# A change to a kernel

A Trainium2 kernel in Tile. Each change is traced through the code before it is run; then its result is given, and at the end why.

## The inputs

From the reference program:

~~~python
D_MODEL = 1024
BATCH = 1
SEQ = 2048
DEPTH = 1
DEC_BATCH = 1
DEC_SEQ = 64
PAST_LEN = 512
CHUNK = 64
D_MIX = D_MODEL
SSM_WIDTH = D_MIX // 2
SSM_GROUP = 16
SSM_GROUPS = SSM_WIDTH // SSM_GROUP
SSM_STATE = 64
SSM_BLOCK = 128
ATTN_WIDTH = D_MIX - SSM_WIDTH
HEAD_DIM = 64
N_HEADS = ATTN_WIDTH // HEAD_DIM
Q_BLOCK = 128
ATTN_SCALE = HEAD_DIM ** -0.5
NORM_EPS = 1e-6
IN_WIDTH = 2 * SSM_WIDTH + 4 * ATTN_WIDTH + N_HEADS
IN_SPLITS = [SSM_WIDTH, 2 * SSM_WIDTH, 2 * SSM_WIDTH + ATTN_WIDTH, 2 * SSM_WIDTH + 2 * ATTN_WIDTH,
             2 * SSM_WIDTH + 3 * ATTN_WIDTH, 2 * SSM_WIDTH + 4 * ATTN_WIDTH]
kernel_name = 'hymba_s5_fox_stream_step'
~~~

The reference program's inputs, by name, type and shape:

~~~text
x_prompt: float32 [1, 2048, 1024]
x_sample: float32 [1, 64, 1024]
cache_k: float32 [1, 1, 512, 8, 64]
cache_v: float32 [1, 1, 512, 8, 64]
cache_logf: float32 [1, 1, 512, 8]
state_ssm_re: float32 [1, 1, 32, 64]
state_ssm_im: float32 [1, 1, 32, 64]
c_prompt: float32 [1, 1024]
c_sample: float32 [1, 1024]
w_ada: float32 [1, 1024, 3072]
b_ada: float32 [1, 3072]
norm_g: float32 [1, 1024]
w_in: float32 [1, 1024, 3080]
b_f: float32 [1, 8]
q_norm_g: float32 [1, 64]
k_norm_g: float32 [1, 64]
ssm_log_dt: float32 [1, 32]
ssm_a_re: float32 [1, 32, 64]
ssm_a_im: float32 [1, 32, 64]
ssm_b_re: float32 [1, 32, 64, 16]
ssm_b_im: float32 [1, 32, 64, 16]
ssm_c_re: float32 [1, 32, 16, 64]
ssm_c_im: float32 [1, 32, 16, 64]
ssm_d: float32 [1, 32, 16]
w_glu: float32 [1, 512, 512]
b_glu: float32 [1, 512]
w_out: float32 [1, 1024, 1024]
~~~

## The kernel

This version passes the check below. Parts that the changes do not touch are left out, as marked.

~~~python
import math
from contextlib import ExitStack, contextmanager
from types import SimpleNamespace
import concourse.bass as bass
import concourse.tile as tile
from concourse import mybir
F32 = mybir.dt.float32
F32R = mybir.dt.float32r
BF16 = mybir.dt.bfloat16
AF = mybir.ActivationFunctionType
ALU = mybir.AluOpType
AX = mybir.AxisListType
PSUM = bass.MemoryType.PSUM
DRAM = bass.MemoryType.DRAM
P = 128
D = 1024
KT = D // P
# ... lines 18 to 21 left out
G = 32
# ... lines 23 to 25 left out
H = 8
# ... lines 27 to 63 left out
        self.bufs = bufs
# ... lines 65 to 99 left out
    def tile(self, shape, dtype, name=None, tag=None, bufs=None):
        n = math.prod(shape[1:]) * (2 if dtype == BF16 else 4)
        key = tag or name
        if key not in self.rings:
            self.ring(key, -(-n // 32) * 32, bufs or self.bufs)
        size, i, slots, made = self.rings[key]
        self.rings[key][1] += 1
        assert n <= size
        at = slots[i % len(slots)]
        if (at, n, dtype) not in made:
            made[at, n, dtype] = self.nc.alloc_sbuf_tensor_at(
                "%s_%d_%d" % (key, at, len(made)), [P, math.prod(shape[1:])], dtype, offset=SBUF + at).ap()
        return shaped(made[at, n, dtype], shape, dtype)
# ... lines 113 to 133 left out
class Banks:
    def __init__(self, mem, *banks):
        self.banks = [mem[b] for b in banks]
    def tile(self, shape, dtype, name=None, tag=None):
        t = self.hold()
        self.free(t)
        return shaped(t[:, :math.prod(shape[1:])], shape, dtype)
    def hold(self):
        return self.banks.pop(0)
    def free(self, t):
        self.banks.append(t)
# ... lines 145 to 153 left out
def Step(tc, a, o, ctx):
    nc = tc.nc
    nosync = mybir.DependencyInfo(mybir.DependencyClass.NoSync, mybir.DependencyReason.DATA)
    S, PL = nc.scalar, nc.gpsimd
    V, PE = Chain(tc, nc.vector, nosync), Chain(tc, nc.tensor, nosync)
    def pool(name, bufs=1, space=None, es=ctx, **kw):
# ... lines 160 to 165 left out
        PL.tensor_tensor(out, x, y, op=op)
# ... lines 167 to 201 left out
    psum = banks(ctx, "bank", 2)
    ident = cst.tile([P, P], F32, name="ident")
    PL.memset(ident, 0.0)
    PL.affine_select(out=ident, in_=ident, compare_op=ALU.not_equal, fill=1.0, base=0,
                     pattern=[[-1, P]], channel_multiplier=1)
# ... lines 207 to 212 left out
    PL.affine_select(out=triu, in_=triu, compare_op=ALU.is_ge, fill=0.0, base=0,
                     pattern=[[1, P]], channel_multiplier=-1)
# ... lines 215 to 218 left out
    PL.affine_select(out=rj, in_=rj, compare_op=ALU.not_equal, fill=1.0, base=64,
                     pattern=[[-1, P]], channel_multiplier=1)
    PL.affine_select(out=rj, in_=rj, compare_op=ALU.not_equal, fill=-1.0, base=-64,
                     pattern=[[-1, P]], channel_multiplier=1)
# ... lines 223 to 230 left out
    def masks():
        tmp = Region(nc, R_MASK)
        for i, (low, row) in enumerate(((True, 0), (False, None), (True, None), (False, 63))):
            x = tmp.tile([P, 2, P], F32, name="sel")
            V.memset(x, 0.0)
            for h in range(2):
                PL.affine_select(out=x[:, h], in_=x[:, h], compare_op=ALU.not_equal, fill=1.0,
                                 base=-64 * h - (0 if low else -64), pattern=[[-1, P]], channel_multiplier=1)
                if row is not None:
                    y = x[:, h, :64] if low else x[:, h, 64:]
                    PL.affine_select(out=y, in_=y, compare_op=ALU.not_equal, fill=0.0, base=-64 * h - row,
                                     pattern=[[0, 64]], channel_multiplier=1)
                    y = x[:, h, 64:] if low else x[:, h, :64]
                    PL.affine_select(out=y, in_=y, compare_op=ALU.not_equal, fill=1.0, base=-64 * h - row,
                                     pattern=[[0, 64]], channel_multiplier=1)
                V.tensor_copy(sel[i][64 * h:64 * h + 64], x[64 * h:64 * h + 64, h])
        for i, sign in enumerate((1, 1, -1, -1)):
            x = tmp.tile([P, 2, 64], F32, name="tri")
            V.memset(x, 0.0)
            for h in range(2):
                PL.affine_select(out=x[:, h], in_=x[:, h], compare_op=ALU.is_ge, fill=NEG, base=64 * h * sign,
                                 pattern=[[sign, 64]], channel_multiplier=-sign)
                if i in (0, 3):
                    PL.affine_select(out=x[:, h], in_=x[:, h], compare_op=ALU.not_equal, fill=NEG,
# ... lines 255 to 261 left out
    gsc = cst.tile([P, KT, 2], F32, name="gsc")
    shf = cst.tile([P, KT, 2], F32, name="shf")
    hbg = cst.tile([P, 4], F32, name="hbg")
    lf = cst.tile([P, 17, H], F32, name="lf")
    V.memset(lf, 0.0)
    cm = cst.tile([P, H, 21], F32, name="cm")
    def split(x, hi, lo, eh=None, el=None, keep=False):
        eh = eh or S
        if eh is V:
            V.tensor_copy(hi, x)
        else:
            i = S.copy(hi, x)
            if keep:
                tc.keep_in_program_order(i)
        if el is V:
            V.tensor_tensor(lo, x, hi, op=ALU.subtract)
        else:
            padd(lo, x, hi, ALU.subtract)
    def rsq(out, ss, n):
        V.tensor_scalar(out, ss, 1.0 / n, EPS, op0=ALU.mult, op1=ALU.add)
        PL.tensor_tensor(out, out, bc(mhalf[:out.shape[0]], list(out.shape)), op=ALU.pow)
    def table(name, *funcs):
        seen = [i for i in nc.cur_bb.bb.instructions if isinstance(i, mybir.InstActivation) and i.func in funcs]
        load = S.preload_act_table_set(name)
        for i in seen:
            tc.add_manual_dep(load.ins, i.name, nosync)
        tables.append(load.ins)
# ... lines 289 to 302 left out
    def mm3(ps, ah, al, bh, bl, first, last):
        PE.matmul(ps, ah, bh, start=first, stop=False)
        PE.matmul(ps, ah, bl, start=False, stop=False)
        PE.matmul(ps, al, bh, start=False, stop=last)
    return SimpleNamespace(**locals())
class Ada:
    def __init__(self, e):
        nc, V, S, PL, PE, a = e.nc, e.V, e.S, e.PL, e.PE, e.a
        self.e = e
# ... lines 312 to 318 stand in the diff
        nc, V, PL, a, sb = e.nc, e.V, e.PL, e.a, self.sb
        self.fetch(2, 0)
        rows = self.rows = sb.tile([P, P], F32, name="rows")
        V.memset(rows, 0.0)
        nc.sync.dma_start(rows[0:8], a["c_prompt"].rearrange("o (k p) -> (o k) p", p=P))
        nc.sync.dma_start(rows[8:16], a["c_sample"].rearrange("o (k p) -> (o k) p", p=P))
        nc.sync.dma_start(rows[16:24], a["norm_g"].rearrange("o (k p) -> (o k) p", p=P))
# ... lines 326 to 329 left out
        self.fetch(2, 1)
        self.cT = sb.tile([P, KT, 32], F32, name="cT")
        V.memset(self.cT, 0.0)
        self.sT = sb.tile([P, KT, 32], F32, name="sT")
        V.memset(self.sT, 0.0)
        self.sel = sb.tile([P, 32], F32, name="sel")
        V.memset(self.sel, 0.0)
        for j in range(4):
            PL.affine_select(out=self.sel, in_=self.sel, compare_op=ALU.not_equal, fill=1.0, base=-32 * j,
                             pattern=[[-1, 32]], channel_multiplier=1)
    def begin(self):
        e = self.e
        V, sb = e.V, self.sb
        pt = self.ps.tile([P, 512], F32, name="pt")
        e.PE.transpose(pt[:, :P], self.rows, e.ident)
        V.tensor_copy(e.mcol, pt[:, :52])
        V.tensor_scalar(e.hbg, e.mcol[:, 48:52], 0.5, None, op0=ALU.mult)
        th = sb.tile([P, 16], F32, name="th")
        e.S.activation(th, e.mcol[:, 0:16], AF.Tanh, scale=0.5)
        sg = sb.tile([P, 16], F32, name="sg")
        V.tensor_scalar(sg, th, 0.5, 0.5, op0=ALU.mult, op1=ALU.add)
        for s in range(2):
            V.tensor_tensor(self.cT[:, :, s], e.mcol[:, 8 * s:8 * s + 8], sg[:, 8 * s:8 * s + 8], op=ALU.mult)
    def fetch(self, n, *halves):
        e = self.e
        if n not in self.w:
            self.w[n] = (self.scales if n in (2, 3) else self.wp).tile([P, KT, 512], F32, name="wada")
        w = self.w[n]
        for k2 in halves or range(2):
            x = e.nc.sync.dma_start(w[:, 4 * k2:4 * k2 + 4], e.w_ada[512 * k2:512 * k2 + 512, n * 512:n * 512 + 512]
                                    .rearrange("(k p) c -> p k c", p=P))
            if n > 3:
                e.tc.keep_in_program_order(x)
        return w
    def steps(self, n):
        w = self.fetch(n)
        yield
        for r in range(2):
            self.half(n, w, self.cT, r)
        self.copy(n)
        if n > 3:
            yield
        self.apply(n)
    def half(self, n, w, lhs, r):
        if not r:
            self.pm[n] = self.ps.tile([P, 512], F32, name="pm")
        c = w[0].shape[-1] if isinstance(w, list) else 512
        for j in range(4):
            k = 4 * r + j
            x = w[r][:, j] if isinstance(w, list) else w[:, k]
            self.e.PE.matmul(self.pm[n][32 * j:32 * j + 32, :c], lhs[:, k], x, start=(r == 0), stop=(r == 1),
                             skip_group_check=True)
    def copy(self, n, c=512):
        self.ms[n] = self.sb.tile([P, 512], F32, name="ms", bufs=2)
        self.e.S.copy(self.ms[n][:, :c], self.pm[n][:, :c])
    def columns(self, n, c):
        pt = self.ps.tile([P, 512], F32, name="pt")
# ... lines 387 to 389 left out
    def apply(self, n):
        e = self.e
        V = e.V
        if n > 3:
            pt = self.ps.tile([P, 512], F32, name="pt")
            e.PE.matmul(pt[:32], self.sel, self.ms[n], start=True, stop=True)
            gt = self.sb.tile([2, 512], F32, name="gt", bufs=2)
            cs = slice((n - 4) * 512, (n - 3) * 512)
            V.tensor_tensor(gt, pt[:2], self.brow[:, cs], op=ALU.add)
            e.nc.sync.dma_start(e.gt_d[:, cs], gt)
            return
        mt = self.columns(n, 4)
        k = slice(4 * (n % 2), 4 * (n % 2) + 4)
        if n < 2:
            V.tensor_tensor(e.shf[:, k], mt, e.bc(e.mcol[:, 24:32][:, k].unsqueeze(2), [P, 4, 2]), op=ALU.add)
            V.tensor_copy(self.sT[:, k, 0:1], e.shf[:, k, 0:1])
        else:
            V.tensor_tensor(e.gsc[:, k], mt, e.bc(e.mcol[:, 32:40][:, k].unsqueeze(2), [P, 4, 2]), op=ALU.add)
            V.scalar_tensor_tensor(e.gsc[:, k], e.gsc[:, k], 1.0, e.bc(e.mcol[:, 16:24][:, k].unsqueeze(2), [P, 4, 2]),
                                   op0=ALU.add, op1=ALU.mult)
    def bias(self, n, w):
        w.bias = self.sb.tile([P, 2, 2], F32, name="ub", bufs=2)
        self.e.V.tensor_copy(w.bias, self.columns(n, 2))
    def shifted(self, w):
        for r in range(2):
            self.half("u", w.raw, self.sT, r)
        self.copy("u", 256)
        self.bias("u", w)
class InProj:
    def __init__(self, e):
        self.e = e
        self.ht = Region(e.nc)
        self.hs = ([0, 512], [36, 512]), ([16, 640], [52, 576])
        self.dec = Region(e.nc, (70, 72), bufs=1)
        self.wp = Region(e.nc, R_WP)
        self.xp = Region(e.nc, R_X, (R_S5U[1] - 4, R_S5U[1]))
        self.ev = Region(e.nc, R_EV, bufs=2)
        self.ev.ring("th", 2048, 2)
        self.hf = Region(e.nc, R_HF, bufs=16)
        self.xs = Region(e.nc, *R_XS, bufs=4)
        self.ps = Banks(e.psum, 1, 2, 3)
        self.h = {}
        self.normed = {}
        self.puts = []
# ... lines 434 to 439 left out
    def parts(self, g):
        return tuple(self.ht.at("h%d" % i, 1024 * at, [P, KT, w], F32R) for i, (at, w) in enumerate(self.hs[g % 2]))
    def load(self, g, i0):
        e = self.e
        xs = self.normed[g, i0] = []
        for i, r, s in self.tiles(g)[i0:i0 + 2]:
            x = (self.xs if g == 1 else self.xp).tile([P, D], F32, tag="x", name="x", bufs=4)
            e.nc.sync.dma_start(x[:r], e.rows(e.x_s if s else e.x_p, i))
            xs.append((x, r))
    def scale(self, g, i0, keep=False):
        e = self.e
        for x, r in self.normed[g, i0]:
            sq = self.xp.tile([P, D], BF16, tag="sq", name="sq")
            ss = self.xp.tile([P, 1], F32, tag="ss", name="ss", bufs=4)
            q = e.S.activation(sq[:r], x[:r], AF.Square, accum_out=ss[:r])
            if keep:
                e.tc.keep_in_program_order(q)
            e.rsq(ss[:r], ss[:r], D)
            e.V.tensor_scalar(x[:r], x[:r], ss[:r], None, op0=ALU.mult)
    def norm(self, g, steps=False):
        e = self.e
        nc, V, S, PL, PE = e.nc, e.V, e.S, e.PL, e.PE
        self.h[g] = hi, lo = self.parts(g)
        ts = self.tiles(g)
        for i0 in range(0, len(ts), 2):
            s = ts[i0][2]
            if not steps:
                self.scale(g, i0)
            xs = self.normed.pop((g, i0))
            c0 = P * i0
            w = sum(r for _, r in xs)
            for k in range(0, KT, 2):
                pt = self.pst.tile([P, 2, 256], F32, tag="tr", name="tr")
                for k2 in range(2):
                    c = 0
                    for x, r in xs:
                        PE.transpose(pt[:, k2, c:c + r], x[:r, (k + k2) * P:(k + k2) * P + P], e.ident[:r, :r])
                        c += r
                hf = self.xp.tile([P, 2, 256], F32, tag="hf", name="hf", bufs=2)
                for k2 in range(2):
                    S.activation(hf[:, k2, :w], pt[:, k2, :w], AF.Identity, scale=e.gsc[:, k + k2, s:s + 1],
                                 bias=e.shf[:, k + k2, s:s + 1])
                e.split(hf[:, :, :w], hi[:, k:k + 2, c0:c0 + w], lo[:, k:k + 2, c0:c0 + w], eh=V, el=V)
                if s:
                    V.tensor_copy(hi[:, k:k + 2, c0 + w:c0 + 2 * w], lo[:, k:k + 2, c0:c0 + w])
                yield
    def put(self):
        for d, hi, lo in self.puts:
            hf = self.hf.tile([P, 2, 256], F32, name="hs")
            self.e.padd(hf, hi, lo)
            self.e.tc.keep_in_program_order(self.e.nc.sync.dma_start(d, hf))
    def get(self, g):
        e = self.e
        hi, lo = self.h[g] = self.parts(g)
        for k in range(0, KT, 4):
            for i in range(2):
                e.nc.sync.dma_start(lo.bitcast(F32)[:, k:k + 4, 256 * i:256 * i + 256], e.h_d[g][:, i, k:k + 4])
        for k in range(KT):
            h, x, b = hi[:, k, :512], lo[:, k, :512], e.shf[:, k, 0:1]
            e.S.activation(h, x.bitcast(F32), AF.Identity, bias=b)
            e.V.scalar_tensor_tensor(x, x.bitcast(F32), b, h, op0=ALU.add, op1=ALU.subtract)
    def fetch(self, *cs):
        w = SimpleNamespace(st=[], hi=[], lo=[], n=sum(n for _, n in cs), bias=None)
        for k0 in range(0, KT, 4):
            st = self.wp.tile([P, 4, 264], F32, tag="wst", name="wst", bufs=2)
            off = 0
            for c, n in cs:
                self.e.nc.sync.dma_start(st[:, :, off:off + n],
                                         self.e.w_in[P * k0:P * k0 + 512, c:c + n].rearrange("(k p) c -> p k c", p=P))
                off += n
            w.st.append(st)
        return w
    def half(self, w, c):
        w = w or SimpleNamespace(st=[], hi=[], lo=[], n=256, bias=None)
        k0 = len(w.st)
        st = self.xp.tile([P, 4, 256], F32, tag="x", name="wx", bufs=4) if c else self.wp.tile(
            [P, 4, 264], F32, tag="wst", name="wst", bufs=2)[:, :, :256]
        self.e.nc.sync.dma_start(st, self.e.w_in[512 * k0:512 * k0 + 512, c:c + 256].rearrange("(k p) c -> p k c", p=P))
        w.st.append(st)
        w.raw = w.st
        return w
    def part(self, w):
        k = len(w.hi)
        st = w.st[k // 4]
        h, l = (self.wp.tile([P, 2, 264], F32R, tag="w" + x, name="w" + x, bufs=5) for x in ("hi", "lo"))
        self.e.split(st[:, k % 4:k % 4 + 2, :w.n], h[:, :, :w.n], l[:, :, :w.n], el=self.e.V)
        w.hi += [h[:, 0], h[:, 1]]
        w.lo += [l[:, 0], l[:, 1]]
# ... lines 528 to 531 left out
    def blocks(self, kind, row, gs, w):
        for g in gs:
# ... lines 534 to 538 left out
            else:
                for i, tile in enumerate(self.tiles(g)):
                    yield 1, g, self.natural(kind, row, g, i, tile, w)
    def channels(self, kind, row, cs, g, t0, n, w):
        e = self.e
        hi, lo = self.h[g]
        t, m = 2 * g + t0 // NCH, n // NCH
        pm = self.ps.tile([P, 512], F32, tag="mm", name="mm")
        for k in range(KT):
            e.mm3(pm[:, :n], w.hi[k][:, cs], w.lo[k][:, cs], hi[:, k, t0:t0 + n], lo[:, k, t0:t0 + n], k == 0, k == KT - 1)
# ... lines 549 to 554 left out
        if kind == "u":
            self.plus(x[:, :256], pm[:, :256], w.bias[:, cs.start // P, 0:1] if g < 2 else None)
            e.nc.sync.dma_start(e.u_d[TC - 1 - t, row:row + P, :NCH], x[:, :256])
            if n > 256:
                e.S.copy(x[:, 256:n].rearrange("p (t c) -> p t c", t=TC)[:, ::-1],
# ... lines 560 to 563 left out
        e.act(x[:, :n], pm[:, :n], AF.Tanh, scale=0.5)
# ... lines 565 to 569 left out
    def natural(self, kind, c0, g, i, tile, w):
        e = self.e
        V, S, PE = e.V, e.S, e.PE
        hi, lo = self.h[g]
# ... lines 574 to 577 left out
        cs = slice(i * P, i * P + r)
        for k in range(KT):
            if s == 0:
                e.mm3(pm[:r, :n], hi[:, k, cs], lo[:, k, cs], w.hi[k][:, :n], w.lo[k][:, :n], k == 0, k == KT - 1)
            else:
                for j, x in enumerate((w.hi[k], w.lo[k])):
                    PE.matmul(pm[:, :n], hi[:, k, 512:640], x[:, :n], start=k == j == 0, stop=k == KT - 1 and j == 1)
            if k % 2:
                yield
        if s:
            both = self.dec.tile([P, 264], F32, name="both")
            S.copy(both[:r, :n], pm[r:, :n])
            V.tensor_tensor(both[:r, :n], both[:r, :n], pm[:r, :n], op=ALU.add)
            pm = both
        S.copy(t[:r], pm[:r, :256])
        if n > 256:
            f = e.lf[:r, 16 if s else 8 * (nr % 2) + nr // 2]
            S.copy(f, pm[:r, 256:264])
# ... lines 596 to 610 left out
    def plus(self, out, x, bias):
        if bias is None:
            self.e.S.copy(out, x)
        else:
            self.e.S.activation(out, x, AF.Identity, bias=bias)
    def first(self, ad):
        e = self.e
        V, S = e.V, e.S
        PAIRS = [(g, i0) for g in range(2) for i0 in (0, 2)]
        for g in range(2):
            self.h[g] = self.parts(g)
        self.load(0, 0)
# ... lines 623 to 632 stand in the diff
        sums, pts = {}, {}
        def squares(n):
            for j, (x, _) in enumerate(xs[n]):
                ss = sums[n, j] = self.xp.tile([P, 1], F32, tag="ss", name="ss", bufs=4)
                if j:
                    sq = self.xp.tile([P, D], BF16, tag="hf", name="sqv", bufs=2)
# ... lines 639 to 654 stand in the diff
            pt, ks, cs = pts[n, p], slice(2 * p, 2 * p + 2), slice(P * i0, P * i0 + 256)
            hi, lo = (x[:, ks, cs] for x in self.h[g])
            for k2 in range(2):
                sc = e.gsc[:, 2 * p + k2, 0:1]
                S.activation(hi[:, k2], pt[:, k2], AF.Identity, scale=sc)
                V.scalar_tensor_tensor(lo[:, k2], pt[:, k2], sc, hi[:, k2], op0=ALU.mult, op1=ALU.subtract)
# ... lines 661 to 666 stand in the diff
            ts = slice(P * i0, P * i0 + 256)
# ... lines 668 to 674 stand in the diff
        def wada(n, r):
            ad.half(n, ad.w[n], ad.cT, r)
            if r:
                ad.copy(n)
        def evict(*ns):
            for n in ns:
                g, i0 = PAIRS[n]
                for c in range(2):
                    x = self.ev.tile([P, 256], F32, tag="ev", name="ue", bufs=4)
                    self.plus(x, acc(n, c), w.bias[:, c, 0:1])
                    e.nc.sync.dma_start(e.u_d[TC - 1 - 2 * g - i0 // 2, P * c:P * c + P, :NCH], x)
        squares(0)
        scale(0)
        ad.begin()
        T(0, 0)
        T(0, 1)
        wada(2, 0)
        wada(2, 1)
        ad.apply(2)
        for p in range(2):
# ... lines 695 to 757 stand in the diff
    def line(self, stretches, side, w):
        share = 0
        for j, (kind, base, row, gs, rate, after) in enumerate(stretches):
            nw = None
            bs = list(self.blocks(kind, row, gs, w))
            at = 0
            more = j + 1 < len(stretches)
            while at < len(bs):
                first = not at and kind != "z"
                now = bs[at:at + (2 if first or more and at == len(bs) - 2 else 1)]
                g = now[-1][1]
                each = sum(size for size, _, _ in now) * (rate[g] if isinstance(rate, dict) else rate) / (KT // 2)
                turns = [[0, 0], [0, 1], [1, 1], [0, 1]] if first else [list(range(len(now)))] * (KT // 2)
                for k, turn in enumerate(turns):
# ... lines 772 to 774 left out
                    if k < KT // 2 - 1:
                        share = self.aside(side, share)
                if at == 0 and more:
                    nw = self.fetch(*self.columns(*stretches[j + 1][:2]))
                at += len(now)
                with self.e.tc.high_priority():
                    for _, _, b in now:
                        next(b, None)
                    if nw and not nw.hi and max(2, len(bs) - 5) <= at <= len(bs) - 2:
                        self.part(nw)
                    if nw and at == len(bs):
                        while len(nw.hi) < KT:
                            self.part(nw)
                    for _, _, b in now if kind in "kq" else ():
# ... lines 789 to 792 left out
                with self.e.tc.high_priority():
                    for _, _, b in now:
                        for _ in b:
                            pass
            w = nw
# ... lines 798 to 807 left out
    def logs(self):
        e = self.e
        nc, V, S, sb, lf = e.nc, e.V, e.S, self.ev, e.lf
        e.table("natural_log_exp_and_others", AF.Tanh, AF.Gelu_apprx_tanh)
        ab = sb.tile([P, 17, H], F32, tag="lab", name="lab", bufs=1)
        e.act(ab, lf, AF.Abs)
        e.act(ab, ab, AF.Exp, scale=-1.0)
        e.act(ab, ab, AF.Ln, bias=1.0)
        e.table("gelu_apprx_tanh_and_others", AF.Exp, AF.Ln, AF.Abs)
        V.scalar_tensor_tensor(lf, lf, 0.0, ab, op0=ALU.min, op1=ALU.subtract)
# ... lines 818 to 821 left out
        cl = self.cl = sb.tile([P, 5, H], F32, tag="cl", name="cl", bufs=1)
# ... lines 823 to 825 left out
    def logf(self, ps):
        e = self.e
        V, PE, sb = e.V, e.PE, self.ev
        for src, n, c0 in ((e.lf, 16, 0), (self.cl, 5, 16)):
            yield
            w = n * H
# ... lines 832 to 834 left out
            pt = ps.tile([P, 512], F32, name="pt")
            PE.matmul(pt[:, :w], e.ones, sv, start=True, stop=True)
            off = sb.tile([P, 16, H], F32, tag="off", name="off", bufs=1)
# ... lines 838 to 845 left out
class S5:
# ... lines 847 to 852 left out
        self.ps = self.pst = Banks(e.psum, 5, 6, 7, 0, 4)
        self.us = {}
    def setup(self):
        e = self.e
        nc, V, S, PL, PE, a = e.nc, e.V, e.S, e.PL, e.PE, e.a
# ... lines 858 to 889 left out
        pt = self.pst.tile([P, 512], F32, tag="tr", name="tr")
# ... lines 891 to 899 left out
        def ts(out, x, s1, s2=None, op0=ALU.mult, op1=ALU.add):
# ... lines 901 to 909 left out
        e.act(self.r8, lam, AF.Exp, scale=float(TC))
# ... lines 911 to 914 left out
        ts(kk, kk, 12582912.0, op0=ALU.add)
# ... lines 916 to 941 left out
        e.act(hs, ang, AF.Sin, scale=0.5)
        e.table("gelu_apprx_tanh_and_others", AF.Sin)
        yield
        cs = tl("cs", [G])
# ... lines 946 to 1049 left out
    def consts(self, s):
        e = self.e
        nc, V, S, PL, PE = e.nc, e.V, e.S, e.PL, e.PE
# ... lines 1053 to 1059 left out
        tc, ts = (p.tile(sh, F32, tag="tmp", name="tmp", bufs=1) for p in (wk, self.up))
# ... lines 1061 to 1066 left out
        V.tensor_tensor(tc, ai, bi, op=ALU.mult)
        V.tensor_tensor(cv, ar, br, op=ALU.mult)
# ... lines 1069 to 1078 left out
        V.tensor_tensor(cv, cv, tc, op=ALU.subtract)
# ... lines 1080 to 1091 left out
        pt = self.pst.tile([P, 512], F32, tag="tr", name="tr")
# ... lines 1093 to 1097 left out
        pt = self.pst.tile([P, 512], F32, tag="tr", name="tr")
# ... lines 1099 to 1120 left out
    def load(self, s):
        us = self.us[s] = self.up.tile([P, GS, CW], F32, name="us", bufs=3)
        for g in range(GS):
            self.e.nc.sync.dma_start(us[:, g], self.group(self.e.u_d, GS * s + g))
    def run(self, s):
        e = self.e
        nc, V, S, PL, PE = e.nc, e.V, e.S, e.PL, e.PE
# ... lines 1128 to 1135 left out
        ps = []
# ... lines 1137 to 1177 left out
        V.tensor_tensor(aa, aa, bb, op=ALU.add)
        self.f[s] = us, aa
    def outs(self, s):
        e = self.e
        nc, V, S, PL, PE = e.nc, e.V, e.S, e.PL, e.PE
# ... lines 1183 to 1195 left out
        for _ in range(5):
# ... lines 1197 to 1220 left out
    def final(self):
        e = self.e
        nc, V, S, PL, PE = e.nc, e.V, e.S, e.PL, e.PE
# ... lines 1224 to 1228 left out
        pt = self.pst.tile([P, 512], F32, tag="tr", name="tr")
# ... lines 1230 to 1236 left out
class Attn:
# ... lines 1238 to 1269 left out
    def bias(self, ps):
        e = self.e
        nc, V, S, PE = e.nc, e.V, e.S, e.PE
        tmp = Region(e.nc, R_GLU)
        one = tmp.tile([P, 8], F32, name="one")
        V.memset(one, 1.0)
        cx = tmp.tile([P, 21, P], F32R, name="cx")
        e.PL.memset(cx.bitcast(F32), 0.0)
        ct = tmp.tile([P, 2, P], F32, name="ct")
        cf = e.cm.rearrange("p h t -> p (h t)")
        pt = ps.tile([P, 512], F32, tag="tr", name="tr")
        PE.transpose(pt[:, :P], cf[:, :P], e.ident)
        PE.transpose(pt[:21 * H - P, P:2 * P], cf[:, P:], e.ident)
        V.tensor_copy(ct[:, 0], pt[:, :P])
        V.tensor_copy(ct[:21 * H - P, 1], pt[:21 * H - P, P:2 * P])
        rows = e.cb_d.rearrange("h (t p) -> (h t) p", p=P)
        nc.sync.dma_start(rows[:P], ct[:, 0])
        nc.sync.dma_start(rows[P:], ct[:21 * H - P, 1])
        yield
        for h in range(2):
            V.tensor_copy(cx[:, :, 64 * h], e.bc(one[:, 0:1], [P, 21]))
            c = e.cm.rearrange("p (a b) t -> p t a b", b=2)[:, :, :, h]
            hi, lo = (cx[:, :, 64 * h + 1:64 * h + 9].rearrange("p t (a b) -> p t a b", b=2)[:, :, :, i] for i in range(2))
            V.tensor_copy(hi, c)
            V.tensor_tensor(lo, c, hi, op=ALU.subtract)
        for t in range(0, 21, 4):
            yield
            n = min(4, 21 - t)
            pt = ps.tile([P, 512], F32R, tag="tr", name="trr")
            for i in range(n):
                PE.transpose(pt[:, i * P:i * P + P], cx[:, t + i], e.identr)
            w = min(512, 20 * P + DEC - t * P)
            S.copy(self.kb[:, t * P:t * P + w], pt[:, :w])
        for hp, ms in enumerate(self.mq):
            for n, m in ms.items():
                e.PL.memset(m.bitcast(F32), 0.0)
                for h in range(2):
                    V.tensor_copy(m[:, :, 64 * h + 2 * hp + 1:64 * h + 2 * hp + 3],
                                  one[:, :2 * n].rearrange("p (t c) -> p t c", t=n))
# ... lines 1309 to 1328 left out
    def load(self):
        e = self.e
        nc = e.nc
        if not self.todo or len(self.loaded) == 4:
            return
        what, hp, kind = self.todo[0]
        if what == "k":
            new = kind == "n"
            if not self.can("kw" if new else "ks", 2):
                return
            nt, rows = (1, DEC) if new else (4, P)
            w = nt * rows
            t0 = 20 if new else 16 if kind == "c" else 4 * kind
            last = self.last(hp, kind)
            c = slice(hp * P, hp * P + P)
            kn = self.mem.tile([P, 4, P], F32, tag="kn", name="kn")
            if new:
                nc.sync.dma_start(kn[:rows, 0], e.k_s[:, c])
            else:
                kd, r0 = (e.ck, 0) if kind == "c" else (e.k_p, 512 * kind)
                nc.sync.dma_start(kn, kd[r0:r0 + 512, c].rearrange("(t p) c -> p t c", p=P))
            hi, lo = (self.claim([P, w], "kw" if new else "ks", last) for _ in range(2))
            self.kv[hp, kind] = hi, lo, self.kb[:, t0 * P:], nt, rows, kind
        else:
            if not self.can("qs", 2):
                return
            i = hp
            hp, qt = self.order[i]
            nt, rows = (4, P) if qt < 4 else (1, P)
            c = slice(hp * P, hp * P + P)
            kn = self.mem.tile([P, 4, P], F32, tag="kn", name="kn")
            if qt < 4:
                nc.sync.dma_start(kn, e.q_d[512 * qt:512 * qt + 512, c].rearrange("(t p) c -> p t c", p=P))
            else:
                nc.sync.dma_start(kn[:64, 0], e.q_d[SEQ:NT, c])
                nc.sync.dma_start(kn[64:128, 0], e.q_d[SEQ:NT, c])
            hi, lo = (self.claim([P, 512], "qs", i) for _ in range(2))
            self.q[i] = hi, lo
        self.loaded.append((self.unit, self.todo.pop(0), kn, nt, rows, hi, lo))
# ... lines 1368 to 1393 left out
        ps = self.twin()
# ... lines 1395 to 1398 left out
    def evict(self):
        for x in self.evicts:
            self.lows.append(x())
        self.evicts = []
# ... lines 1403 to 1406 left out
    def turned(self, late, to=None):
        e = self.e
        if self.smq and (late or self.smq[0][0] < self.unit) and self.can("sm", 1):
            _, i, nt = self.smq.pop(0)
# ... lines 1411 to 1414 left out
            def evict():
                e.S.copy(sm[:73, :nt * P], pt[:73, :nt * P])
                self.ready[i] = sm
                return lambda: None
            return evict
        _, (what, i, _), x, nt, rows, hi, lo = self.loaded.pop(0)
        pt = self.f.tile([P, 512], F32, tag="tr", name="tr") if to is None else to
# ... lines 1422 to 1424 left out
        def evict():
            e.S.copy(hi[:, :w], pt[:, :w])
            if what == "q":
                self.qat[i] = self.unit
            return lambda: e.V.tensor_tensor(lo[:, :w], pt[:, :w], hi[:, :w], op=ALU.subtract)
# ... lines 1430 to 1451 left out
    def maxima(self):
        e = self.e
        V = e.V
# ... lines 1455 to 1472 left out
        ts = slice(t * P, t * P + P)
        n = (t + 1) * P if kind == qt else (kt - 1) * P + rows
        ps = self.twin()
# ... lines 1476 to 1531 left out
    def scores(self, tile, kd, t):
        e = self.e
        V, PL = e.V, e.PL
# ... lines 1535 to 1541 left out
        ps = self.twin()
# ... lines 1543 to 1556 left out
    def add(self, tile, i, p, rows, c0, n):
# ... lines 1558 to 1563 left out
        else:
            x = tile.acc
            if i == 1:
                tile.acc = self.mem.tile([P, 2, 512], F32, tag="acc", name="acc")
# ... lines 1568 to 1614 left out
    def sums(self, tile):
        e = self.e
        n, nq = tile.nz, tile.nq
        pt = self.f.tile([P, 512], F32, tag="tr", name="sum") if tile.qt < 4 else e.psum[0][:, P:2 * P]
# ... lines 1619 to 1642 left out
    def run(self, out):
# ... lines 1644 to 1651 left out
        e.V.strict = True
# ... lines 1653 to 1661 left out
        for at, unit in enumerate(units):
# ... lines 1663 to 1672 left out
            for i, blocks, first, last in unit:
# ... lines 1674 to 1680 left out
                tiles[i] = SimpleNamespace(hp=hp, qt=qt, nq=nq, nz=nz, z=z, q=self.q[i] + (self.ready[i],),
                                           acc=None, n=0, nb=4 * qt + 4, rest=[],
# ... lines 1683 to 1764 left out
        for _ in range(16):
# ... lines 1766 to 1772 left out
        e.V.strict = False
        return weights
class Glu:
# ... lines 1776 to 1790 left out
        for _ in range(3):
# ... lines 1792 to 1801 left out
    def load(self, b):
        if b < self.steps:
            t, j = divmod(b, 2)
            y = self.y[b] = self.wk.tile([P, 2, CW], F32, name="yt", bufs=6)
            self.e.nc.sync.dma_start(y, self.e.ys_d[t, 256 * j:256 * j + 256].rearrange("(k p) c -> p k c", p=P))
# ... lines 1807 to 1811 left out
    def part(self, b):
        if b < self.steps:
            hl = self.yt[b] = [self.wk.tile([P, 2, CW], F32R, name="y" + i, bufs=4) for i in "hl"]
            self.e.split(self.y[b], *hl)
    def mm(self, b):
# ... lines 1817 to 1823 left out
        for c in range(2):
            pg = self.ps.tile([P, CW], F32)
            cs = slice((2 * j + c) * P, (2 * j + c + 1) * P)
# ... lines 1827 to 1832 left out
        e.V.tensor_tensor(x, x, self.z[b], op=ALU.mult)
        e.nc.sync.dma_start(e.ms_d[256 * j:256 * j + 256, t].rearrange("(k p) c -> p k c", p=P), x)
class Out:
# ... lines 1836 to 1841 left out
        self.b, self.a, self.x, self.acc, self.tmp, self.gate = {}, {}, {}, {}, {}, {}
        self.d, self.raw = [], []
# ... lines 1844 to 1859 left out
        e.tc.keep_in_program_order(e.V.tensor_tensor(b22, b22, b12, op=ALU.subtract))
        e.padd(b12, b12, b11, ALU.subtract)
        e.V.tensor_tensor(t2, b22, b11, op=ALU.add)
# ... lines 1863 to 1868 left out
    def fetch(self, t, k, to=None):
        self.b[t, k] = to or tuple(self.mem.tile([P, 512], F32R, name="%s%s%d" % (x, t, k)) for x in "hl")
        for i in range(2):
            self.e.nc.sync.dma_start(self.b[t, k][i].bitcast(F32), self.e.t_d[t][k, i])
    def weights(self):
# ... lines 1874 to 1882 left out
        def part():
            st, key = late.pop(0)
            h, l = (mem.tile([P, 512], F32R, name="o%s%s%d" % ((x,) + key)) for x in "hl")
            e.tc.keep_in_program_order(e.S.copy(h, st))
            low = lambda: e.V.tensor_tensor(l, st, h, op=ALU.subtract)
            low() if self.idle() else self.lows.append(low)
            self.b[key] = h, l
# ... lines 1890 to 1962 left out
    def load(self, p, *js):
        for j in js or (0, 1):
            m = self.mem.tile([P, 4, 2 * P], F32, tag="m%d" % j, name="m%d" % j)
            self.e.nc.sync.dma_start(m, (self.e.ms_d, self.e.ma_d)[j][:, p, :NCH].rearrange("(k p) c -> p k c", p=P))
            self.a.update({(p, "a%d%d" % (i + 1, j + 1)): m[:, :, P * i:P * i + P] for i in range(2)})
# ... lines 1968 to 1979 left out
    def split(self, p, *names, keep=False):
        for name in names:
            hi, lo = (self.mem.tile([P, 4, P], F32R, tag="m" + x + name, name="m" + x) for x in "hl")
            self.e.split(self.a[p, name], hi, lo, el=self.e.V, keep=keep)
            self.a[p, name] = hi, lo
    def multiply(self, acc, a, b, first=True):
        ah, al = a
        for k in range(4):
            bh, bl = self.b[b, k]
            for q, (lhs, rhs) in enumerate(((ah, bh), (ah, bl), (al, bh))):
                self.e.PE.matmul(acc, lhs[:, k], rhs, start=first and k == q == 0, stop=k == 3 and q == 2,
                                 skip_group_check=True)
    def temp(self):
        return self.mem.tile([P, 512], F32, tag="ot", name="ot")
    def product(self, p, n):
        e = self.e
        S, V = e.S, e.V
# ... lines 1997 to 2000 left out
        acc = self.acc[p, bank]
# ... lines 2002 to 2043 left out
    def decode(self, n):
        e = self.e
        acc = self.ps.hold()
# ... lines 2047 to 2051 left out
        e.V.tensor_tensor(v[:DEC], v[:DEC], acc[:DEC], op=ALU.add)
        self.ps.free(acc)
        self.finish(16, n, v)
    def plain(self, i, n, j):
        if not j:
            self.acc[i, n] = self.ps.hold()
        acc = self.acc[i, n]
        self.multiply(acc, self.a[0, "a%d%d" % (i + 1, j + 1)], "b%d%d" % (j + 1, n + 1), j == 0)
        if j:
            self.finish(i, n, self.temp(), acc)
            self.ps.free(acc)
    def run(self, weights):
# ... lines 2064 to 2071 left out
        for _ in weights:
            pass
        self.load(2)
# ... lines 2075 to 2077 left out
        self.fetch("t3", 3, [self.mem.at("late", x, [P, 512], F32R) for x in self.mem.rings["ost"][2][:2]])
        for i, n in ((0, 1), (1, 1), (0, 0), (1, 0)):
            self.plain(i, n, 0)
        for k in range(4):
            self.fetch("t4", k, self.b["b12", k])
# ... lines 2083 to 2095 left out
        for p in range(1, 8):
# ... lines 2097 to 2115 left out
            if q:
                self.split(q, "s3", "a12")
                if q < 7:
                    self.load(q + 1)
# ... lines 2120 to 2123 left out
            self.product(p, 3)
            self.product(p, 4)
def body(tc, a, o):
    with ExitStack() as top:
        e = Step(tc, a, o, top)
        low = top.enter_context(ExitStack())
        fixed = e.psum
# ... lines 2131 to 2137 stand in the diff
            w = ip.first(ad)
        ip.put()
        e.params()
        out = Out(e)
        s5_setup = s5.setup()
        made = []
        def second():
            ip.load(2, 0)
            ip.load(2, 2)
            yield
            for i0 in (0, 2):
                ip.scale(2, i0, True)
                yield
            gates = [ad.steps(n) for n in (4, 5)]
            yield
            for n, _ in enumerate(ip.norm(2, True)):
                if n % 4 == 3:
                    ip.load(3, n // 4 * 2)
                yield
            ip.scale(3, 0, True)
            yield
            yield
            ip.scale(3, 2, True)
            yield
            for n, _ in enumerate(ip.norm(3, True)):
                if n == 3:
                    ip.load(3, 4)
                    for x in gates:
                        next(x)
                if n == 6:
                    ip.scale(3, 4, True)
# ... lines 2169 to 2172 left out
            for x in gates:
                for _ in x:
# ... lines 2175 to 2179 left out
        def rest():
            yield from second()
            ip.ev.rings["th"][2].append(int(1024 * R_TH))
            yield from s5_setup
            c = 0
            for n, _ in enumerate(s5.sets()):
                if n % 10 == 5 and ip.forget == 1:
                    ip.forget = n
                    ip.logs()
# ... lines 2189 to 2199 left out
            yield from ip.logf(s5.ps)
            made.append(Attn(e))
            yield
            yield from made[0].bias(s5.ps)
# ... lines 2204 to 2206 left out
        e.PE.strict = True
        ts = [("u", 256, 256, (0, 1, 2), {0: 1, 1: 2, 2: 2}, None),
              ("u", 0, 0, (2, 3), {2: 2.5, 3: 4}, None), ("u", 256, 256, (3,), 4, None)]
        for half in ((2, 3), (0, 1)):
            for i, (kind, base, row) in enumerate(ip.PARTS):
                after = (lambda g: ip.get(g - 2)) if half[0] and i == 9 else None
                if not half[0] and not i:
                    after = ip.began
                ts.append((kind, base, row, half, {"v": 2, "z": 1.5}.get(kind, 1), after))
        ip.line(ts, side, w)
        n = 0
        for _ in side:
# ... lines 2219 to 2223 left out
        e.psum = fixed
# ... lines 2225 to 2232 left out
        e.PE.strict = False
        out.ps = Banks(e.banks(top, "last", 6) + e.psum, *range(8))
# ... lines 2235 to 2258 left out
~~~

## The check

Each version is built for the chip and then run in the instruction-level simulator with its race detector on. The run must end, and the outputs must be finite and agree with the reference within bounds. A version can fail by a data race, a semaphore race, a deadlock, NaN or inf, wrong values, a read of memory that it has not written, or a refusal by the build. The simulator fills memory that was never written with NaN and refuses most reads of bytes that still belong to an earlier tile. Tile gives a tile its slot at its first write; tiles of one tag take their slots in the order in which the code first writes them, while other ready work may be reordered; a deadlock over slots is found when the kernel is built.

## Change 1, to the kernel above

~~~diff
--- before.py
+++ after.py
@@ -312,7 +312,7 @@
         self.sb = sb = Region(e.nc, R_S5C)
         self.scales = Region(e.nc, (18, 36), (54, 72), bufs=2)
         self.wp = Region(e.nc, (R_S5K[0], R_S5U[1] - 4), bufs=2)
-        self.ps = Banks(e.psum, 6, 7)
+        self.ps = Banks(e.psum, 7)
         self.w, self.pm, self.ms = {}, {}, {}
     def start(self):
         e = self.e
@@ -623,10 +623,10 @@
         ad.start()
         w = self.half(None, 0)
         self.load(0, 2)
+        self.load(1, 0)
+        self.load(1, 2)
         ad.fetch(3)
         self.half(w, 0)
-        self.load(1, 0)
-        self.load(1, 2)
         ad.fetch(0)
         ad.fetch(1)
         xs = [self.normed.pop(x) for x in PAIRS]
@@ -639,16 +639,16 @@
                     V.tensor_tensor_reduce(sq, x, x, 1.0, 0.0, ALU.mult, ALU.add, accum_out=ss)
                 else:
                     S.activation(self.xp.tile([P, D], BF16, tag="sq", name="sq"), x, AF.Square, accum_out=ss)
-            for j in (1, 0):
+            for j in range(2):
                 e.rsq(sums[n, j], sums[n, j], D)
         def scale(n):
-            for j in (1, 0):
+            for j, eng in enumerate((e.PL, V)):
                 x = xs[n][j][0]
-                V.tensor_scalar(x, x, sums[n, j], None, op0=ALU.mult)
+                eng.tensor_scalar(x, x, sums[n, j], None, op0=ALU.mult)
         def T(n, p):
             pt = pts[n, p] = self.pst.tile([P, 2, 256], F32, tag="tr", name="tr")
             for k2 in range(2):
-                for j in (1, 0):
+                for j in range(2):
                     e.PE.transpose(pt[:, k2, P * j:P * j + P], xs[n][j][0][:, (2 * p + k2) * P:(2 * p + k2) * P + P], e.ident)
         def H(n, p):
             g, i0 = PAIRS[n]
@@ -661,6 +661,10 @@
             self.puts.append((e.h_d[g][:, i0 // 2, ks], hi, lo))
         def acc(n, c):
             return e.psum[((1, 2), (3, 5))[n % 2][c]][:, 256 * (n // 2):256 * (n // 2) + 256]
+        for n in range(4):
+            for c in range(2):
+                e.PE.matmul(acc(n, c), e.ident, ad.sT.rearrange("p k c -> p (k c)"), start=True, stop=False,
+                            skip_group_check=True)
         def M(n, p, cols=(0, 1)):
             g, i0 = PAIRS[n]
             hi, lo = self.h[g]
@@ -668,7 +672,9 @@
             for c in cols:
                 cs = slice(P * c, P * c + P)
                 for k in (2 * p, 2 * p + 1):
-                    e.mm3(acc(n, c), w.hi[k][:, cs], w.lo[k][:, cs], hi[:, k, ts], lo[:, k, ts], k == 0, k == KT - 1)
+                    for a, b in ((w.hi, hi), (w.hi, lo), (w.lo, hi)):
+                        e.PE.matmul(acc(n, c), a[k][:, cs], b[:, k, ts], start=False, stop=k == KT - 1 and a is w.lo,
+                                    skip_group_check=True)
         def TH(n, p):
             T(n, p)
             H(n, p)
@@ -695,63 +701,66 @@
             self.part(w)
         H(0, 0)
         H(0, 1)
+        squares(1)
         M(0, 0)
-        squares(1)
         M(0, 1)
         scale(1)
+        squares(2)
+        T(1, 0)
+        H(1, 0)
+        scale(2)
+        T(1, 1)
+        H(1, 1)
+        M(1, 0)
+        squares(3)
+        T(2, 0)
+        H(2, 0)
+        M(1, 1)
+        scale(3)
+        T(2, 1)
+        H(2, 1)
+        M(2, 0)
         wada(3, 0)
-        TH(1, 0)
-        TH(1, 1)
+        T(3, 0)
+        H(3, 0)
+        M(2, 1)
+        T(3, 1)
         wada(3, 1)
-        M(1, 0, (0,))
+        H(3, 1)
+        M(3, 0)
         T(0, 2)
         ad.apply(3)
-        M(1, 0, (1,))
+        M(3, 1)
         T(0, 3)
-        M(1, 1)
-        self.part(w)
-        H(0, 2)
-        self.part(w)
-        H(0, 3)
-        squares(2)
-        M(0, 2)
-        TH(1, 2)
-        M(0, 3)
-        TH(1, 3)
-        scale(2)
-        M(1, 2)
-        TH(2, 0)
-        M(1, 3)
-        TH(2, 1)
-        squares(3)
+        for p in (2, 3):
+            self.part(w)
+            H(0, p)
         nw = self.half(self.half(None, 256), 256)
-        for p, x in enumerate(((2, 2), (2, 3), (3, 0), (3, 1))):
-            M(2, p)
-            TH(*x)
-            if p < 2:
-                wada(0, p)
-            if p == 1:
-                scale(3)
-            if p == 2:
-                ad.apply(0)
-                wada(1, 0)
-        wada(1, 1)
-        M(3, 0)
-        TH(3, 2)
-        self.part(nw)
-        ad.apply(1)
-        M(3, 1)
-        TH(3, 3)
-        for r in range(2):
-            ad.half("u", w.raw, ad.sT, r)
-        ad.copy("u", 256)
-        self.part(nw)
-        M(3, 2)
-        ad.bias("u", w)
-        evict(0, 2)
-        self.part(nw)
-        M(3, 3)
-        self.part(nw)
+        for n in range(4):
+            for p in (2, 3):
+                M(n, p)
+                if n < 3:
+                    T(n + 1, p)
+                    H(n + 1, p)
+                if n == 0:
+                    wada(0, p - 2)
+                if (n, p) == (1, 2):
+                    ad.apply(0)
+                    wada(1, 0)
+                if (n, p) == (1, 3):
+                    wada(1, 1)
+                    self.part(nw)
+                if (n, p) == (2, 2):
+                    ad.apply(1)
+                if (n, p) == (2, 3):
+                    for r in range(2):
+                        ad.half("u", w.raw, ad.sT, r)
+                    ad.copy("u", 256)
+                if (n, p) == (3, 2):
+                    ad.bias("u", w)
+                    evict(0, 2)
+        for _ in range(3):
+            self.part(nw)
         evict(1, 3)
         ad.shifted(nw)
         return nw
@@ -2131,7 +2140,7 @@
         e.psum = e.banks(low, "low", 6) + fixed
         ip = InProj(e)
         s5 = S5(e)
-        ip.pst = Banks(e.psum, 0, 4)
+        ip.pst = Banks(e.psum, 0, 4, 6)
         ad = Ada(e)
         e.masks()
         with e.ordered():
~~~

### Trace

**1. Hunks in order.**
- `Ada.ps` goes from banks 6, 7 to bank 7 only.
- `first`: both `self.load(1, …)` calls move ahead of `ad.fetch(3)` and the second `self.half(w, 0)`.
- `squares`, `scale`, `T`: j now runs 0, 1; row tile 0 is scaled on `e.PL`, row tile 1 on V.
- New matmuls of `e.ident` by `ad.sT` into each `acc(n, c)`, `start=True`.
- `M`: three matmuls with `start=False` replace `mm3`.
- The main schedule is rewritten: p = 0, 1 for all four pairs, then p = 2, 3. `wada(3, ·)` now follows H of pairs 1 and 2.
- `ip.pst` goes from banks 0, 4 to 0, 4, 6.

**2. One bank for `Ada`.** Could a `pt` land on a `pm` that is still accumulating? `tile` pops and re-appends the only bank, so every tile is bank 7. For n = 2: `wada(2, 0)`, `wada(2, 1)` (which ends in `ad.copy`), then `apply(2)` takes `pt`. For n = 3: between `wada(3, 0)` and `wada(3, 1)` stand only H, M and T calls, on other banks. n = 0: `wada(0, 0)` and `wada(0, 1)` follow M(0,2) and M(0,3), and `apply(0)` follows M(1,2). n = 1: halves after M(1,2) and M(1,3), `apply(1)` after M(2,2). "u": both halves and the copy after M(2,3), `bias` after M(3,2). Gates 4 and 5: `steps` runs both halves and the copy with no yield between them. No pm is clobbered.

**3. Load order.** g = 1 loads go to `self.xs`, four slots, four tiles. g = 0 takes the four "x" slots of `xp`. `nw = self.half(self.half(None, 256), 256)` takes "x" slots 0 and 1, pair 0's tiles. Their last reads are T(0,2) and T(0,3), both earlier in the code. Nothing is lost there.

**4. Scaling.** `sums` has 4 slots, two per pair: `squares(2)` reuses pair 0's after `scale(0)`, and `squares(3)` reuses pair 1's after `scale(1)`. `e.PL.tensor_scalar` works on fp32 SBUF with a [P,1] scalar, so GpSimd meets no PSUM operand.

**5. The zeroing matmuls.** `acc` puts pairs 0 and 2 in banks 1 and 2, and pairs 1 and 3 in banks 3 and 5, at columns 0:256 and 256:512. Does the second `start=True` spoil the first half? The Trainium skill's PSUM page says that such a matmul clears the bits of the whole bank but leaves the data. After n = 2, bank 1 columns 0:256 have clear bits and columns 256:512 have set bits over zeros. M(0,0)'s first matmul overwrites and sets; later ones add. M(2,0) adds onto zero. Both halves come out right, and nothing afterwards sets start in these banks before `evict`. `sT` is 8·32 = 256 columns, zeroed in `ad.start()`, and first changed by `apply(0)`, much later in the code. This holds.

**6. Transposes.** `pst` rotates 0, 4, 6: T(0,0) bank 0, T(0,1) bank 4, T(1,0) bank 6, T(1,1) bank 0 after H(0,0). At the other double, T(0,2) gets 6 and T(0,3) gets 0, with H(3,1) having read bank 4. There are never more than two outstanding.

**7. Weight parts.** `whi`/`wlo` have 5 slots. w fills 0..3, and the first `part(nw)` takes slot 4. The other three take slots 0..2 after M(3,3), the last reader of w. No conflict.

**8. What H of g = 1 overwrites.** `H(2, 0)` now stands before `wada(3, 0)`. Do the h tiles share bytes with the ada weights? `parts(1)` uses `([16, 640], [52, 576])` with `1024 * at`: hi occupies 16K to 36K with 2560 bytes per k; lo occupies 52K to 70K with 2304 bytes per k. `self.scales = Region(e.nc, (18, 36), (54, 72), bufs=2)` holds w[2] and w[3], 8·512·4 = 16 KiB each, one per range. `(70, 72)` for `dec`, just past lo's end, shows the same KiB unit. So these are the same bytes, and only program order keeps them apart.

**9. Old order against new order.** Before: `wada(3, 0)`, TH(1,0), TH(1,1), `wada(3, 1)`, and pair 2's TH only much later. Every read of w[3] preceded the first write of h[1]. After: `T(2, 0)`, `H(2, 0)`, `M(1, 1)`, `scale(3)`, `T(2, 1)`, `H(2, 1)`, `M(2, 0)`, and only then `wada(3, 0)`. w[2] is safe, being consumed before H(0,0).

**10. Bytes.** Take w[3] in the second range from 54K. H(2,0) writes lo for k = 0, 1, columns 0:256. For k = 1 that is 52K+2304 to 52K+3328, which is offsets 256 to 1280 of w[3]: row tile k = 0, columns 64 to 319. H(2,1) writes k = 2 at 52K+4608 to 52K+5632, offsets 2560 to 3584 (w[3] k = 1, columns 128 to 383), and k = 3 at offsets 4864 to 5888 (w[3] k = 2, columns 192 to 447).

The ring placement code is left out, so the other placements need a test. Were the slot at the top of its range, 56K to 72K, k = 2 of lo (56.5K to 57.5K) would still hit. Were w[3] in the first range, hi k = 2 at 16K+5120 = 21K to 22K lies inside both 18K to 34K and 20K to 36K. Every placement overlaps.

**11. Is w[3] fetched again?** `fetch` issues its DMAs once, at `ad.fetch(3)`. `wada` calls `ad.half(n, ad.w[n], …)` directly, so nothing restores the bytes. `half` with r = 0 reads `w[:, 0..3]`, offsets 0 to 8K, so the damaged k = 0, 1, 2 enter the matmuls as low parts of the normalised activations in place of weights.

**12. What follows from it.** `apply(3)` forms `gsc[:, 4:8]` from that sum. H(n, 2) and H(n, 3) scale half of all channels by it, for every prompt row of groups 0 and 1, and the later norms of groups 2 and 3 use it too. The replaced values are small residuals, hence finite, but many of w[3]'s terms are simply gone: about half the columns of three of the eight k tiles. The gain is wrong by a good part of its modulation.

**13. Kind of failure.** Would it show as a race first? The passing code already reuses these addresses between `scales` and h with no printed wait, so accesses over the shared bytes are likely ordered by address. Then DMA write, H write and PE read follow program order, leaving a clean, wrong read. The bytes are written, so no NaN. An ownership refusal is possible, but these are fixed-address tensors rather than pool slots.

**14. Weighing.** The bank, bit and slot changes hold. The one fault, certain under any placement of the two slots, is h[1] written over w[3] before `wada(3, 0)` reads it. The expected result is finite outputs beyond the bounds; a refused read of another tile's data or a race report is less likely.

Verdict before the run: it gives wrong values (chance of passing: 4 in 100).

### Result

The version read memory that it had not written, or went out of bounds.

~~~text
RuntimeError: Attempt to read data for sbuf tensor wada_55296_1_297 (id: 48) accessed memory that's potentially conflicting with
  - h1_53248_1_248 (line 117, 
~~~

## Trying a fix

Steps 8 to 11 found it. `wada_55296` is w[3] at 54 KiB; `h1_53248` is the low tile of `parts(1)` at 52 KiB, written by `H(2, 0)`. The message is cut after `(line 117, `. Both `wada(3, ·)` halves must precede `H(2, 0)`; the new order of pairs can stay.

~~~diff
--- before.py
+++ after.py
@@ -713,4 +713,6 @@
         H(1, 1)
         M(1, 0)
+        wada(3, 0)
+        wada(3, 1)
         squares(3)
         T(2, 0)
@@ -721,10 +723,8 @@
         H(2, 1)
         M(2, 0)
-        wada(3, 0)
         T(3, 0)
         H(3, 0)
         M(2, 1)
         T(3, 1)
-        wada(3, 1)
         H(3, 1)
         M(3, 0)
~~~

Both halves of w[3] are now read before any write of h[1], while pair 1 writes only h[0], outside both `scales` ranges. Bank 7 holds pm[3] until `ad.copy(3)`, and `apply(3)` still comes before `H(0, 2)`. The two slots of `ms` suffice. What remains is a fault the stop hid: an overlap through a left-out region, or how the simulator treats the zeroing matmuls. The printed orders show neither, so a pass is likely. Chance of passing: 85 in 100.

The patched version passed the check.

The run confirms the move of the two halves together; the version was not run on a chip. The patch cures the fault and gives up the interleaving of these halves with pair 3. "Both halves must precede `H(2, 0)`" is too strong by bytes: `wada(3, 1)` reads `w[3]` from offset 8192, and pairs 2 and 3 at p = 0, 1 write only up to 6912. No run moved one half alone, so whether the check goes by these bytes or by the whole tile, and would accept a later `wada(3, 1)`, is open.

## Why change 1 failed

The deciding rule is the check's rule on ownership: most reads through one tile of bytes that belong to another are refused, and here `H(2, 0)` had written `h1` over part of `w[3]`. Before the change, `wada(3, 0)` and `wada(3, 1)` stood ahead of `TH(2, 0)`, which kept the reads first.

A chip that kept the code's order would be harmed (not run): `M(2, 0)` needs the output of `H(2, 0)` and stands before `wada(3, 0)` on TensorE. That the schedule keeps this order rests on `e.ordered()`, whose code is left out. The Trainium skill's TensorE page says that MATMULs start in program order.

The trace in hindsight. Steps 8 to 11 reach the cause, and their placement of `w[3]` in the second range agrees with the message. The false step is 13. It foresaw "a clean, wrong read" and discounted a refusal because "these are fixed-address tensors rather than pool slots". That assumed, unchecked, that ownership is followed for pool slots only, while the check's statement has no such limit.

The printed `Region.tile` calls `alloc_sbuf_tensor_at` with a name for each key and address, and the message names two tensors in that form over shared bytes; `h1` comes from `self.ht.at`, whose code is left out. Step 14 ranked wrong values above the refusal on the strength of step 13, though values are compared only after a run that ends. Step 12's account of the damage describes a chip, not this run. The patched version passed with the rest of the change in place, so no second fault showed.

To carry over. When a reordering moves writes of one fixed-address tensor ahead of the last read of another that shares its bytes, compute both byte ranges; in this check most such overlapping reads are themselves refused, before any values are compared.
